# Two-layer transformer trunk: convolution, retention, sigmoid stick-breaking attention, squared-ReLU MLPs

A Trainium2 kernel in Tile, and a series of changes to it. Each change is traced through the code, then its result is given.

Weights stream in as units that `prepare` splits into rounded high and remainder parts, and `products` runs three matmuls per K-tile and output slice into PSUM. While a gemm runs, `between.step()` advances a list of generator chains and the fill `conv_all`, so retention, gating, convolution and attention work is emitted between matmuls. The first layer mixes a gated 31-tap convolution with four retention heads, and the second runs attention over eight head pairs by the step table `ATT`; an MLP follows each. Inside the manual-schedule regions each compute engine takes its instructions in the order the code emits them, and Tile adds the waits between engines and for the slots of each tag.

## The inputs

The reference program's inputs, by name, type and shape:

~~~text
x: float32 [1, 512, 1024]
meta: float32 [16, 1024]
norm_mix_g: float32 [2, 1024]
norm_mlp_g: float32 [2, 1024]
even_w_in: float32 [1, 1024, 5120]
even_ret_gn_g: float32 [1, 4, 256]
even_conv_w: float32 [1, 31, 1024]
even_conv_b: float32 [1, 1024]
even_conv_ln_g: float32 [1, 1024]
even_conv_ln_b: float32 [1, 1024]
even_w_out: float32 [1, 2048, 1024]
odd_w_qkv: float32 [1, 1024, 3072]
odd_q_norm_g: float32 [1, 64]
odd_k_norm_g: float32 [1, 64]
odd_w_o: float32 [1, 1024, 1024]
mlp_w1: float32 [2, 1024, 4096]
mlp_w2: float32 [2, 4096, 1024]
~~~

## The kernel

This version passes the check below.

~~~python
import math
from contextlib import ExitStack
import numpy as np
import concourse.bass as bass
import concourse.tile as tile
from concourse import mybir
from concourse._compat import with_exitstack
F32 = mybir.dt.float32
F32R = mybir.dt.float32r
BF16 = mybir.dt.bfloat16
AF = mybir.ActivationFunctionType
ALU = mybir.AluOpType
PSUM = bass.MemoryType.PSUM
P = 128
SEQ = 512
NMETA = 16
T = SEQ + NMETA
HT = T // 2
D = 1024
NK = D // P
DFF = 4 * D
TAPS = 31
TAS = [3, 3, 3, 4, 4, 5, 6, 6]
TAP = 0.69
WAIT = (2, 2, 1, 1)
LW = (4, 3)
CAP = 2
SD = 5
UP = 46
WARM, LAG, RK = 10, 2, 0
ZS, TS, VS = (0, 3, 5, 6), (9, 10, 11, 13), (16, 17)
KW, AW, VW = (3, 4), 11, 4
ES, MS = (25, 30), 22
ATT = {}
for a_ in range(2):
    for q_ in range(4):
        ATT.setdefault(12 * a_ + ZS[q_], []).append(("Z", a_, q_))
        ATT.setdefault(12 * a_ + TS[q_], []).append(("T", a_, 3 - q_))
    for i_, kb_ in enumerate(((3, 2), (1, 0))):
        ATT.setdefault(12 * a_ + VS[i_], []).append(("V", a_, kb_))
    ATT.setdefault(ES[a_], []).append(("E", a_))
ATT.setdefault(MS, []).append(("M",))
EPS = 1e-6
RH = 4
SBH = 16
PC_NORM = 0
PC_QN = PC_NORM + 4 * NK
PC_KN = PC_QN + 1
PC_CONVW = PC_KN + 1
PC_CONVB = PC_CONVW + NK * TAPS
PC_LNG = PC_CONVB + NK
PC_LNB = PC_LNG + NK
PC_GN = PC_LNB + NK
NPC = PC_GN + NK
CC_ID = 0
CC_ONE = CC_ID + P
CC_BLK = CC_ONE + P
CC_CAUS = CC_BLK + P
CC_COS = CC_CAUS + P
CC_SIN = CC_COS + T
CC_MASK = CC_SIN + T
CC_KDEC = CC_MASK + RH * P
CC_S = CC_KDEC + RH
CC_S2 = CC_S + RH
NCC = CC_S2 + RH
RET_LOGG = [math.log1p(-(2.0 ** (-5.0 - h))) for h in range(RH)]
RET_GC = [math.exp(P * lg) for lg in RET_LOGG]
DBG = None
KA = 6
def unit_order():
    units = []
    for j in range(NK):
        units += [("w_in", 0, 4096 + j * P), ("w_in", 0, 3072 + j * P)]
    for h in range(RH + 1):
        if h < RH:
            units += [("w_in", 0, 512 + h * P), ("w_in", 0, h * P)]
            units += [("w_in", 0, 1024 + h * 256 + e * P) for e in range(2)]
        if h > 0:
            units += [("w_in", 0, 2048 + (h - 1) * 256 + e * P) for e in range(2)]
    for part in range(2):
        units += [("w_out", part * D, m * P) for m in range(NK)]
    units += mlp_units(0)
    for p in range(8):
        units += [("w_qkv", 0, p * P), ("w_qkv", 0, D + p * P), ("w_qkv", 0, 2 * D + p * P)]
    units += [("w_oa", 0, m * P) for m in range(NK)]
    units += [("w_ob", KA * P, m * P) for m in range(0, NK, NK // (NK - KA))]
    units += mlp_units(1)
    return units
MLP_STEPS = [(1, 0), (1, 1), (2, 0), (1, 2), (2, 1), (1, 3), (2, 2), (2, 3)]
def mlp_units(layer):
    units = []
    for which, c in MLP_STEPS:
        for m in range(NK):
            if which == 1:
                units.append((f"w1_{layer}", 0, c * D + m * P))
            else:
                units.append((f"w2_{layer}", c * D, m * P))
    return units
@with_exitstack
def trunk(ctx, tc, xT, wts, par, con, out):
    nc = tc.nc
    pool = lambda name, **kw: ctx.enter_context(tc.tile_pool(name=name, **kw))
    cp = pool("const", bufs=1)
    wp = pool("wts", bufs=2)
    sp = pool("small", bufs=2)
    act = pool("act", bufs=1)
    def psums():
        st = ExitStack()
        return (st, st.enter_context(tc.tile_pool(name="pmm", bufs=2, space=PSUM, reuse_waits="tile")),
                st.enter_context(tc.tile_pool(name="pax", bufs=4, space=PSUM, reuse_waits="tile")))
    psum, pmm, pax = psums()
    pt = cp.tile([P, PC_CONVW], F32, name="pt")
    ca = cp.tile([P, CC_COS], F32, name="ca")
    ident = ca[:, CC_ID:CC_ID + P]
    ones = ca[:, CC_ONE:CC_ONE + P]
    col = lambda c: pt[:, c:c + 1]
    mcol = lambda c: ptm[:, c - PC_CONVW:c - PC_CONVW + 1]
    h = [act.tile([P, T], F32, name=f"h{m}") for m in range(NK)]
    state = {"unit": 0}
    order = unit_order()
    raws, ready = [], []
    def load(n=1):
        u = len(raws)
        raws.append(wp.tile([P, NK, P], F32, tag="raw", name=f"raw{u}", bufs=2))
        for i in range(n):
            ks = slice(i * NK // n, (i + 1) * NK // n)
            nc.sync.dma_start(raws[u][:, ks], wts[u, :, ks])
    def prepare(n=1):
        u = state["unit"]
        if u == len(order):
            return
        state["unit"] = u + 1
        if u == len(raws):
            load()
        raw = raws[u]
        hi = wp.tile([P, NK, P], F32R, tag="whi", name=f"whi{u}", bufs=3)
        lo = wp.tile([P, NK, P], F32R, tag="wlo", name=f"wlo{u}", bufs=3)
        att = order[u][0] in ("w_qkv", "w_oa")
        copy = nc.vector.tensor_copy if att or u == 0 else nc.scalar.copy
        eng = nc.gpsimd if 3 <= u < UP or att else nc.vector
        if eng is nc.vector:
            between.spent(1.1)
        ready.append((order[u][0], hi, lo))
        def part(i):
            ks = slice(i * NK // n, (i + 1) * NK // n)
            copy(hi[:, ks], raw[:, ks])
            eng.tensor_tensor(lo[:, ks], raw[:, ks], hi[:, ks].bitcast(F32), ALU.subtract)
        part(0)
        return lambda: [part(i) for i in range(1, n)]
    def weights(what, ahead=True):
        name, hi, lo = ready.pop(0)
        assert name == what, (name, what)
        if ahead:
            prepare()
        return hi, lo
    def two(ap):
        return ap.rearrange("p (a b) -> p a b", a=2)
    class Between:
        def __init__(self):
            self.chains, self.fill, self.left, self.put_off = [], None, 0.0, []
        def later(self, us, op, *args):
            self.put_off.append((us, op, args))
        def step(self, us=1.36):
            self.left += us
            late, self.put_off = self.put_off, []
            for chain in list(self.chains):
                took = next(chain, self)
                if took is self:
                    self.chains.remove(chain)
                elif took:
                    self.left += took[0] - took[1]
            for took, op, args in late:
                op(*args)
                self.left -= took
            self.left = min(self.left, CAP)
            while self.fill and self.left > 0:
                took = next(self.fill, None)
                if took is None:
                    break
                self.left -= took
        def spent(self, us):
            self.left -= us
        def chain_up(self):
            while self.chains or self.put_off:
                self.chains = [c for c in self.chains if next(c, self) is not self]
                late, self.put_off = self.put_off, []
                for _, op, args in late:
                    op(*args)
        def finish(self):
            self.chain_up()
            for _ in self.fill:
                pass
            self.fill = None
    between = Between()
    def products(ps, w, k, x, first, last):
        hi, lo = w
        for t, (a, b) in enumerate(((hi, x[0]), (hi, x[1]), (lo, x[0]))):
            for sl, p in ps:
                nc.tensor.matmul(p, a[:, k, :], b[:, sl], start=(first and t == 0), stop=(last and t == 2))
    def gemm(what, x, n, at=NK):
        w = weights(what)
        ps = pmm.tile([P, 2, 512], F32, tag="mm", name=f"mm{state['unit']}")
        width = HT if n == T else SEQ
        halves = [(slice(i * width, i * width + width), ps[:, i, :width]) for i in range(n // width)]
        for k in range(NK):
            if k == at:
                between.chain_up()
            products(halves, w, k, x[k], k == 0, k == NK - 1)
            if k % 2:
                between.step()
        return ps[:, :, :HT] if n == T else ps[:, 0, :SEQ]
    def v2(ap, n):
        return two(ap) if n == T else ap
    def new_set(pl, tag, name):
        return [
            (pl.tile([P, T], F32R, tag=f"{tag}h{k}", name=f"{name}h{k}"),
             pl.tile([P, T], F32R, tag=f"{tag}l{k}", name=f"{name}l{k}"))
            for k in range(NK)
        ]
    def split(dst, src, n):
        nc.scalar.copy(dst[0][:, :n], src)
        nc.vector.tensor_tensor(dst[1][:, :n], src, dst[0][:, :n].bitcast(F32), ALU.subtract)
    def split_g(dst, src, g, n):
        nc.scalar.activation(dst[0][:, :n], src, AF.Copy, scale=g)
        nc.vector.scalar_tensor_tensor(
            dst[1][:, :n], src, g, dst[0][:, :n].bitcast(F32), ALU.mult, ALU.subtract)
    class Sum:
        def __init__(self, name, n):
            self.acc, self.name, self.n, self.i = None, name, n, 0
        def add(self, src):
            if self.acc is None:
                self.acc = src
                return
            new = sp.tile([P, T], F32, tag="sum", name=f"{self.name}s{self.i}")
            self.i += 1
            nc.gpsimd.tensor_tensor(new[:, :self.n], self.acc, src, ALU.add)
            self.acc = new[:, :self.n]
        def total(self, dst, scale, bias=0.0, banks=None):
            w = HT if self.n == T else SEQ
            for hf in range(self.n // w):
                sl = slice(hf * w, hf * w + w)
                pool_, tag = banks or (pax, "ax")
                ps = pool_.tile([P, 512], F32, tag=tag, name=f"{self.name}ps{hf}")[:, :w]
                nc.tensor.matmul(ps, ones, self.acc[:, sl], start=True, stop=True)
                nc.vector.tensor_scalar(dst[:, sl], ps, scale, bias, ALU.mult, ALU.add)
    def square(src, n, name):
        sq = sp.tile([P, T], F32, tag="sq", name=name)
        nc.scalar.activation(sq[:, :n], src, AF.Square)
        return sq[:, :n]
    def rsqrt_table(y, t, xv):
        nc.scalar.activation(y, xv, AF.Abs_reciprocal_sqrt)
        nc.scalar.activation(t, y, AF.Square)
    def rsqrt_newton(y, t, xv):
        nc.vector.scalar_tensor_tensor(t, t, -0.5, xv, ALU.mult, ALU.mult)
        nc.vector.scalar_tensor_tensor(y, t, 1.5, y, ALU.add, ALU.mult)
    def rsqrt(dst, xv, shape, name, pl=None, tag="rs"):
        full = [P, shape[1]] if shape[1] < SEQ else [P, T]
        t = (pl or sp).tile(full, F32, tag=f"{tag}t", name=f"{name}t", bufs=1)[:, :shape[1]]
        rsqrt_table(dst, t, xv)
        rsqrt_newton(dst, t, xv)
    def rstd(sums, name, scaled=False, pl=None, tag="rb", banks=None):
        n = sums.n
        xv = sp.tile([P, T], F32, tag="xv", name=f"{name}xv", bufs=1)
        sums.total(xv, 1.0 / D, EPS, banks)
        rb = (pl or sp).tile([P, T], F32, tag=tag, name=f"{name}rb", bufs=1)
        rsqrt(rb[:, :n], xv[:, :n], [P, n], name)
        if scaled:
            nc.vector.tensor_scalar(xv[:, :n], xv[:, :n], EPS, None, ALU.mult)
            return rb, xv
        return rb
    def residual(what, x, n, norm=None, xset=None, name="", keep=True):
        s = Sum(name, n) if norm is not None else None
        for m in range(NK):
            ps = gemm(what, x, n)
            nc.vector.tensor_tensor(v2(h[m][:, :n], n), ps, v2(h[m][:, :n], n), ALU.add)
            if norm is not None:
                split_g(xset[m], h[m][:, :n], col(PC_NORM + norm * NK + m), n)
                s.add(square(h[m][:, :n], n, f"{name}q{m}"))
        return s
    poolA = ExitStack()
    actA = poolA.enter_context(tc.tile_pool(name="actA", bufs=1, reuse_waits="tile"))
    mix = ExitStack()
    mp = mix.enter_context(tc.tile_pool(name="mix", bufs=1, reuse_waits="tile"))
    mp2 = mix.enter_context(tc.tile_pool(name="mix2", bufs=2, reuse_waits="tile"))
    ctm = mp.tile([P, NCC - CC_COS], F32, name="ctm")
    ptm = mp.tile([P, NPC - PC_CONVW], F32, name="ptm")
    ct = lambda c, n=1: ctm[:, c - CC_COS:c - CC_COS + n]
    HW = T + TAPS - 1
    hdn = [mp.tile([P, HW], F32, name=f"hdn{j}") for j in range(NK)]
    setA = new_set(actA, "A", "xn")
    setB = new_set(act, "B", "og")
    engines = {nc.tensor.engine, nc.vector.engine, nc.scalar.engine, nc.gpsimd.engine}
    manual = ExitStack()
    manual.enter_context(tc.manual_schedule(engines=engines))
    oz = cp.tile([P, 2], F32, name="oz")
    warm, zero = oz[:, 0:1], oz[:, 1:2]
    nc.vector.memset(warm, 1.0)
    nc.vector.memset(zero, 0.0)
    nc.scalar.activation(warm, warm, AF.Abs_reciprocal_sqrt)
    idle = mp2.tile([P, T], F32, tag="rox", name="idle").bitcast(BF16)[:, :512]
    nc.vector.memset(idle, 0.0)
    ps = pax.tile([P, 512], F32, tag="ax", name="idle_ps")
    for _ in range(WARM):
        nc.tensor.matmul(ps, idle[:, :P], idle, start=True, stop=True)
    for j in range(NK):
        nc.gpsimd.memset(hdn[j][:, T:], 0.0)
    nc.sync.dma_start(pt, par[:, :PC_CONVW])
    nc.sync.dma_start(h[0], xT[0])
    load(2)
    for m in range(1, NK):
        if m == LAG + 1:
            load()
        nc.sync.dma_start(h[m], xT[m])
    nc.sync.dma_start(ca, con[:, :CC_COS])
    load()
    nc.sync.dma_start(ptm, par[:, PC_CONVW:])
    nc.sync.dma_start(ctm, con[:, CC_COS:])
    s = Sum("n0", T)
    ws, ps01 = [], []
    def open_block():
        ws.append(weights("w_in", False))
        ps = pmm.tile([P, 2, 512], F32, tag="mm", name=f"mm0_{len(ws)}")
        ps01.append((ps, [(slice(f * HT, f * HT + HT), ps[:, f, :HT]) for f in range(2)]))
    def follow(i, m):
        products(ps01[i][1], ws[i], m, setA[m], m == 0, m == NK - 1)
    def squared(m):
        sq = mp2.tile([P, T], F32, tag="qk"[m % 2] + "r", name=f"n0q{m}")
        if m % 2:
            nc.vector.tensor_tensor(sq, h[m], h[m], ALU.mult)
        else:
            nc.scalar.activation(sq, h[m], AF.Square)
        s.add(sq)
    for m in range(NK):
        if m == 0:
            rest = prepare(2)
            open_block()
        split_g(setA[m], h[m], col(PC_NORM + m), T)
        if m == 1:
            rest()
        if m:
            squared(m - 1)
        follow(0, m)
        if m == LAG:
            prepare()
            open_block()
            for k in range(m):
                follow(1, k)
        if m >= LAG:
            follow(1, m)
    squared(NK - 1)
    prepare()
    prepare()
    ysum = Sum("ys", T)
    gated_in = []
    def conv(j):
        x = hdn[j]
        tap = lambda s: mcol(PC_CONVW + j * TAPS + TAPS - 1 - s)
        acc = [mp2.tile([P, T], F32, tag=f"acc{e}", name=f"acc{j}_{e}", bufs=1) for e in range(3)]
        TA = TAS[j]
        def aside():
            nc.scalar.activation(acc[2], x[:, 0:T], AF.Identity, scale=tap(0), bias=mcol(PC_CONVB + j))
            for s in range(1, TA):
                yield
                t = mp2.tile([P, T], F32, tag="ctap", name=f"ctap{j}_{s}", bufs=1)
                nc.scalar.activation(t, x[:, s:s + T], AF.Copy, scale=tap(s))
                nc.gpsimd.tensor_tensor(acc[2], acc[2], t, ALU.add)
        side = aside()
        for s in range(TA, TAPS):
            a = acc[s % 2]
            if s < TA + 2:
                nc.vector.tensor_scalar(a, x[:, s:s + T], tap(s), None, ALU.mult)
            else:
                nc.vector.scalar_tensor_tensor(a, x[:, s:s + T], tap(s), a, ALU.mult, ALU.add)
            yield TAP
            if (s - TA) % SD == 1:
                next(side, None)
        for _ in side:
            pass
        nc.vector.tensor_tensor(x[:, :T], acc[0], acc[1], ALU.add)
        nc.gpsimd.tensor_tensor(x[:, :T], x[:, :T], acc[2], ALU.add)
        ysum.add(x[:, :T])
        yield TAP
    def wait(n):
        for _ in range(n):
            yield
    free = []
    def conv_all():
        for j in range(NK):
            while len(gated_in) <= j:
                yield None
            yield from conv(j)
        yield from wait(LW[0])
        mu = mp2.tile([P, T], F32, tag="ctap", name="mu", bufs=1)
        ysum.total(mu, 1.0 / D)
        yield 0.8
        s = Sum("ln", T)
        for j in range(NK):
            y = hdn[j][:, :T]
            nc.vector.tensor_tensor(y, y, mu, ALU.subtract)
            s.add(square(y, T, f"lnq{j}"))
            yield 0.65
            if j % 2:
                yield None
        yield from wait(LW[1])
        xv = sp.tile([P, T], F32, tag="xv", name="lnxv", bufs=1)
        s.total(xv, 1.0 / D, EPS)
        yield 0.8
        yield None
        rl = mp2.tile([P, T], F32, tag="acc2", name="lnrb", bufs=1)
        t = sp.tile([P, T], F32, tag="rst", name="lnt", bufs=1)
        rsqrt_table(rl, t, xv)
        yield from wait(2)
        rsqrt_newton(rl, t, xv)
        yield 1.4
        while not free:
            yield None
        sets = new_set(actA, "A", "cv")
        free.append(sets)
        sg = {}
        for j in range(NK + 3):
            if j >= 3:
                hi, lo = sets[j - 3]
                nc.vector.tensor_tensor(lo, hdn[j - 3][:, :T], hi.bitcast(F32), ALU.subtract)
                yield 0.65
            if 2 <= j < NK + 2:
                y = hdn[j - 2][:, :T]
                nc.vector.tensor_tensor(y, y, sg.pop(j - 2), ALU.mult)
                nc.scalar.copy(sets[j - 2][0], y)
                yield 0.65
            if j < NK:
                y = hdn[j][:, :T]
                sg[j] = mp2.tile([P, T], F32, tag=("acc0", "acc1", "sg")[j % 3], name=f"lsg{j}", bufs=1 + j % 3 // 2)
                nc.vector.tensor_tensor(y, y, rl, ALU.mult)
                nc.scalar.activation(sg[j], y, AF.Sigmoid, scale=mcol(PC_LNG + j), bias=mcol(PC_LNB + j))
                nc.gpsimd.tensor_scalar(y, y, mcol(PC_LNG + j), mcol(PC_LNB + j), ALU.mult, ALU.add)
                yield 0.65
            yield None
    def normed(parts, name):
        t = mp2.tile([P, T], F32, tag="xnf", name=name, bufs=1)
        for sl, ps in parts:
            v = (lambda x: two(x)) if sl.stop - sl.start == T else (lambda x: x)
            nc.vector.tensor_tensor(v(t[:, sl]), ps, v(rb0[:, sl]), ALU.mult)
        between.spent(0.65)
        return t
    whole = lambda ps: [(slice(0, T), ps)]
    def gate(j, parts):
        t = normed(parts, f"gt{j}")
        sg = mp2.tile([P, T], F32, tag="sg", name=f"sg{j}")
        nc.scalar.activation(sg, t, AF.Sigmoid)
        nc.gpsimd.tensor_tensor(sg, sg, rb0, ALU.mult)
        return sg
    def value(j, ps, sg):
        nc.vector.tensor_tensor(two(hdn[j][:, :T]), ps, two(sg), ALU.mult)
        gated_in.append(j)
        between.spent(0.65)
    w = weights("w_in", False)
    halves = [(slice(f * HT, f * HT + HT), pax.tile([P, 512], F32, tag="ax", name=f"mm2_{f}")[:, :HT]) for f in range(2)]
    for k in range(NK):
        products(halves, w, k, setA[k], k == 0, k == NK - 1)
        if k == RK:
            rb0 = rstd(s, "n0")
    v2d = lambda i: ps01[i][0][:, :, :HT]
    value(0, v2d(1), gate(0, whole(v2d(0))))
    prepare()
    sg = gate(1, halves)
    between.fill = conv_all()
    value(1, gemm("w_in", setA, T), sg)
    cos, sin = ct(CC_COS, T), ct(CC_SIN, T)
    for j in range(2, NK):
        sg = gate(j, whole(gemm("w_in", setA, T)))
        value(j, gemm("w_in", setA, T), sg)
        if j in (2, 3):
            t = (cos, sin)[j - 2]
            nc.gpsimd.tensor_tensor(t, t, rb0, ALU.mult)
    CH = [(512, 16), (384, P), (256, P), (128, P), (0, P)]
    def rotary(ps, name):
        xs = mp2.tile([P, T], F32, tag="rox", name=f"{name}x")
        r = mp2.tile([P, T], F32, tag=name[0] + "r", name=f"{name}r")
        nc.scalar.copy(two(xs[0:64, :]), ps[64:128])
        nc.scalar.copy(two(xs[64:128, :]), ps[0:64])
        nc.vector.tensor_tensor(two(r), ps, two(cos), ALU.mult)
        nc.gpsimd.tensor_tensor(xs, xs, sin, ALU.mult)
        nc.gpsimd.tensor_tensor(r, r, xs, ALU.add)
        between.spent(0.65)
        return r
    def head(hd):
        kr = rotary(gemm("w_in", setA, T), f"k{hd}")
        qr = rotary(gemm("w_in", setA, T), f"q{hd}")
        vt = []
        for e in range(2):
            pv = gemm("w_in", setA, T)
            v = mp2.tile([P, T], F32, tag=f"vT{e}", name=f"vT{hd}_{e}", bufs=1)
            nc.vector.tensor_tensor(two(v), pv, two(rb0), ALU.mult)
            vt.append(v)
            between.spent(0.65)
        between.chains.append(retention(hd, kr, qr, vt))
    held = {}
    def retention(hd, kr, qr, vt):
        yield from wait(2)
        kdec = ct(CC_KDEC + hd)
        mask = ct(CC_MASK + hd * P, P)
        mv = mp2.tile([P, 5, 2], F32, tag="mv", name=f"mv{hd}", bufs=2)
        nc.gpsimd.memset(mv, 1.0)
        os_ = []
        Pst = old = None
        for c in range(len(CH) + 1):
            if c < len(CH):
                c0, n = CH[c]
                cs = slice(c0, c0 + n)
                pv = pax.tile([P, 512], F32, tag="ax", name=f"pv{hd}_{c}")
                nc.tensor.matmul(pv[:n, 384:384 + n], kr[:, cs], qr[:, cs], start=True, stop=True)
                for e in range(2):
                    nc.tensor.transpose(pv[:n, e * P:(e + 1) * P], vt[e][:, cs], ident)
                nc.tensor.transpose(pv[:n, 2 * P:3 * P], kr[:, cs], ident)
                st = mp2.tile([P, P], F32, tag="st", name=f"st{hd}_{c}")
                nc.vector.tensor_tensor(st[:n, :n], pv[:n, 384:384 + n], mask[:n, :n], ALU.mult)
                vk = mp2.tile([P, 2 * P], F32, tag="vk", name=f"vk{hd}_{c}")
                nc.scalar.copy(vk[:n], pv[:n, :2 * P])
                kt = mp2.tile([P, P], F32, tag="kt", name=f"kt{hd}_{c}")
                nc.scalar.activation(kt[:n], pv[:n, 2 * P:3 * P], AF.Copy, scale=kdec[:n])
                new = cs, n, st, vk, kt
            if old:
                cs, n, st, vk, kt = old
                b = c - 1
                po = pax.tile([P, 512], F32, tag="ax", name=f"po{hd}_{b}")
                nc.tensor.matmul(po[:n, :256], st[:n, :n], vk[:n], start=True, stop=Pst is None)
                if Pst is not None:
                    nc.tensor.matmul(po[:n, :256], qr[:, cs], Pst, start=False, stop=True)
                if b < 4:
                    nc.tensor.matmul(po[:, 256:], kt[:n], vk[:n], start=True, stop=True)
                    st_ = mp2.tile([P, 256], F32, tag="P", name=f"P{hd}_{b}")
                    if Pst is None:
                        nc.vector.tensor_copy(st_, po[:, 256:])
                    else:
                        nc.vector.scalar_tensor_tensor(st_, Pst, RET_GC[hd], po[:, 256:], ALU.mult, ALU.add)
                    Pst = st_
                bs = mp2.tile([P, 6], F32, tag="bs", name=f"bs{hd}_{b}")
                nc.vector.bn_stats(bs[:n], po[:n, :256])
                nc.vector.bn_aggr(mv[:n, b, :], bs[:n])
                o = mp2.tile([P, 256], F32, tag=f"o{b}", name=f"o{hd}_{b}")
                nc.scalar.copy(o[:n], po[:n, :256])
                os_.append(o)
            old = new
            yield 1.7, 1.2
            yield from wait(WAIT[hd] - 1)
        sc = ct(CC_S + hd)
        sc2 = ct(CC_S2 + hd)
        xv = mp2.tile([P, 5], F32, tag="gxv", name=f"gxv{hd}")
        nc.vector.tensor_scalar(xv, mv[:, :, 1], sc2, EPS, ALU.mult, ALU.add)
        rs = mp2.tile([P, 5], F32, tag="grs", name=f"grs{hd}")
        t = mp2.tile([P, 5], F32, tag="gnt", name=f"gnt{hd}")
        rsqrt_table(rs, t, xv)
        yield 0, 0.1
        yield None
        rsqrt_newton(rs, t, xv)
        nc.vector.tensor_scalar(rs, rs, sc, None, ALU.mult)
        for c, (c0, n) in enumerate(CH):
            nc.vector.tensor_scalar(os_[c][:n], os_[c][:n], mv[:n, c, 0:1], rs[:n, c:c + 1], ALU.subtract, ALU.mult)
        yield 0, 2.2
        yield None
        held[hd] = os_
    def gating(hd):
        for e in range(2):
            t = normed(whole(gemm("w_in", setA, T)), f"rgt{hd}_{e}")
            sg = mp2.tile([P, T], F32, tag="sg", name=f"rsg{hd}_{e}")
            nc.scalar.activation(sg, t, AF.Sigmoid)
            g = mp2.tile([P, T], F32, tag="gs", name=f"gs{hd}_{e}")
            between.later(0.7, nc.vector.scalar_tensor_tensor, g, t, mcol(PC_GN + 2 * hd + e), sg, ALU.mult, ALU.mult)
            between.chains.append(gated(hd, e, g))
    def gated(hd, e, g):
        yield None
        while hd not in held:
            yield None
        es = slice(e * P, (e + 1) * P)
        px_ = pax.tile([P, 512], F32, tag="ax", name=f"px{hd}_{e}")
        pt_ = pax.tile([P, 512], F32, tag="ax", name=f"pt{hd}_{e}")
        for c, (c0, n) in enumerate(CH):
            d = px_[:, :NMETA] if c == 0 else pt_[:, c0:c0 + P]
            nc.tensor.transpose(d, held[hd][c][:n, es], ident[:n, :n])
        nc.vector.tensor_tensor(g[:, :SEQ], pt_, g[:, :SEQ], ALU.mult)
        nc.vector.tensor_tensor(g[:, SEQ:], px_[:, :NMETA], g[:, SEQ:], ALU.mult)
        hi, lo = setB[2 * hd + e]
        nc.scalar.copy(hi, g)
        between.later(0.65, nc.vector.tensor_tensor, lo, g, hi.bitcast(F32), ALU.subtract)
        yield 0.6, 0.8
    head(0)
    head(1)
    gating(0)
    head(2)
    gating(1)
    head(3)
    gating(2)
    gating(3)
    free.append(True)
    def plus(m, ps):
        nc.vector.tensor_tensor(two(h[m]), ps, two(h[m]), ALU.add)
        between.spent(0.65)
    for m in range(NK):
        plus(m, gemm("w_out", setB, T, NK - 2 if m == 0 else NK))
    between.finish()
    setC = free[1]
    setD = new_set(act, "B", "x1")
    s = residual("w_out", setC, T, 2, setD, "n1")
    manual.close()
    mix.close()
    if DBG:
        DBG("h_mix0", h)
    NQ, MW = 4, 32
    caus = cp.tile([P, P], BF16, name="caus")
    nc.vector.tensor_copy(caus, ca[:, CC_CAUS:CC_CAUS + P])
    idb = cp.tile([P, P], BF16, name="idb")
    nc.vector.tensor_copy(idb, ident)
    def mlp(layer, x, s, n, mine, after):
        rb = None
        with tc.tile_pool(name=f"mlp{layer}", bufs=1, reuse_waits="tile") as pl, tc.tile_pool(name=f"mlpt{layer}", bufs=2, reuse_waits="tile") as pt2:
            hid = {}
            res = None
            for which, c in MLP_STEPS:
                if which == 1:
                    hid[c] = new_set(*(mine if c % 2 == 0 else (pl, "C")), f"hid{layer}{c}")
                    for m in range(NK):
                        if rb is None:
                            early = [gemm(f"w1_{layer}", x, n)]
                            rb = rstd(s, f"m{layer}")
                        ps = early.pop(0) if early else gemm(f"w1_{layer}", x, n)
                        r = pt2.tile([P, T], F32, tag="r", name=f"r{layer}{c}{m}")[:, :n]
                        q = pt2.tile([P, T], F32, tag="q", name=f"q{layer}{c}{m}")[:, :n]
                        nc.vector.scalar_tensor_tensor(v2(r, n), ps, 0.0, v2(rb[:, :n], n), ALU.max, ALU.mult)
                        dh, dl = hid[c][m]
                        nc.scalar.activation(dh[:, :n], r, AF.Square)
                        nc.scalar.activation(q, r, AF.Square)
                        nc.vector.tensor_tensor(dl[:, :n], q, dh[:, :n].bitcast(F32), ALU.subtract)
                elif c < 3:
                    residual(f"w2_{layer}", hid[c], n)
                else:
                    res = after(hid[c])
        return res
    setE = None
    def after0(x):
        nonlocal setE
        setE = new_set(act, "B", "x2")
        return residual("w2_0", x, T, 1, setE, "n2")
    s = mlp(0, setD, s, T, (actA, "A"), after0)
    if DBG:
        DBG("h_l0", h)
    poolA.close()
    psum.close()
    att = ExitStack()
    ap1 = att.enter_context(tc.tile_pool(name="att1", bufs=1, reuse_waits="tile"))
    ap2 = att.enter_context(tc.tile_pool(name="att2", bufs=2, reuse_waits="tile"))
    attp = ExitStack()
    pat = attp.enter_context(tc.tile_pool(name="pat", bufs=3, space=PSUM, reuse_waits="tile"))
    ppo = attp.enter_context(tc.tile_pool(name="ppo", bufs=1, space=PSUM, reuse_waits="tile"))
    pqk = attp.enter_context(tc.tile_pool(name="pqk", bufs=4, space=PSUM, reuse_waits="tile"))
    manual = ExitStack()
    manual.enter_context(tc.manual_schedule(engines=engines))
    Eb = [ap1.tile([P, T - P * q], F32, name=f"E{q}") for q in range(NQ)]
    Wm = [ap1.tile([P, NQ, 2, 2 * MW], F32, name=f"Wm{b}") for b in range(2)]
    vT = ap1.tile([P, SEQ + 4 * MW], F32, name="vT")
    KQ = [256, 256, 384, 512]
    wTh = [ap1.tile([P, KQ[k]], F32R, name=f"wTh{k}") for k in range(4)]
    wTl = [ap1.tile([P, KQ[k]], F32R, name=f"wTl{k}") for k in range(4)]
    mT = ap1.tile([P, SEQ], F32R, name="mT")
    vm = [ap1.tile([P, 2, 2, 64], F32R, name=f"vm{b}") for b in range(2)]
    oT = [ap1.tile([P, SEQ], F32, name=f"oT{p}") for p in range(8)]
    e2t = ap1.tile([P, NQ, 2], F32, name="e2t")
    blk = ap1.tile([P, P], F32R, name="blk")
    def clear():
        nc.vector.tensor_copy(blk, ca[:, CC_BLK:CC_BLK + P])
        for q in range(NQ):
            nc.gpsimd.memset(Eb[q][:, 0:1], 1.0)
        nc.gpsimd.memset(vT[:, T:], 0.0)
        for t in (wTh[0][:, P:], wTl[0][:, P:], vm[0], vm[1]):
            nc.gpsimd.memset(t.bitcast(F32), 0.0)
        for t in Wm:
            nc.gpsimd.memset(t, 0.0)
    def gemm_parts(what, x, n, ks=range(NK), w=None, each=None):
        hi, lo, at = w or (*weights(what), 0)
        state["part"] = state.get("part", 0) + 1
        width = HT if n == T else SEQ
        parts = []
        for hf in range(n // width):
            ps = pqk.tile([P, 512], F32, tag="qk", name=f"qk{state['part']}_{hf}")
            parts.append((slice(hf * width, hf * width + width), ps[:, :width]))
        for i, k in enumerate(ks):
            products(parts, (hi, lo), at + i, x[k], i == 0, i == len(ks) - 1)
            between.step(0.68)
            if each:
                each(k)
        return parts
    def bank(name, tag="at"):
        return pat.tile([P, 512], F32, tag=tag, name=name)
    def queries(p):
        (_, ps), = gemm_parts("w_qkv", setE, SEQ)
        raw = sp.tile([P, T], F32, tag="sum", name=f"qraw{p}")[:, :SEQ]
        nc.scalar.copy(raw, ps)
        hl = ap1.tile([P, 2, SEQ], F32R, tag="qhl", name=f"qhl{p}")
        xv = ap2.tile([P, NQ, 2], F32, tag="qxv", name=f"qxv{p}")
        if p == 0:
            token_norm()
        def chain():
            nc.scalar.activation(hl[:, 0], raw, AF.Copy, scale=col(PC_QN))
            yield
            nc.vector.scalar_tensor_tensor(hl[:, 1], raw, col(PC_QN), hl[:, 0].bitcast(F32), ALU.mult, ALU.subtract)
            pq = bank(f"pq{p}")
            for q in range(NQ):
                nc.tensor.transpose(pq[:, q * P:(q + 1) * P], raw[:, q * P:(q + 1) * P], ident)
            sq = sp.tile([P, T], F32, tag="sq", name=f"qsq{p}")[:, :SEQ]
            nc.scalar.activation(sq, pq, AF.Square)
            yield from wait(2)
            nc.vector.tensor_reduce(xv, sq.rearrange("p (q a d) -> p q a d", q=NQ, a=2), mybir.AxisListType.X, ALU.add)
            nc.vector.scalar_tensor_tensor(xv, xv, 1.0 / 64, e2t, ALU.mult, ALU.add)
            Q2 = []
            for a in range(2):
                rows = slice(64 * a, 64 * a + 64)
                q2 = ap2.tile([P, 2, SEQ], F32R, tag=f"Q2{a}", name=f"Q2_{p}{a}")
                for hf in range(2):
                    nc.sync.dma_start(q2[64 * hf:64 * hf + 64].bitcast(F32), hl[rows].bitcast(F32))
                Q2.append(q2)
            got[p] = [Q2]
        between.chains.append(chain())
        return xv
    def keys(p, qxv):
        raw = sp.tile([P, T], F32, tag="sum", name=f"kraw{p}")
        xv = ap1.tile([P, T], F32, tag="hxv", name=f"kxv{p}")
        parts = gemm_parts("w_qkv", setE, T)
        for sl, ps in parts:
            nc.scalar.copy(raw[:, sl], ps)
        sq = sp.tile([P, T], F32, tag="sq", name=f"ksq{p}")
        sh = (ap1.tile([P, T], F32R, tag="hy", name=f"ksh{p}"), sp.tile([P, T], F32R, tag="rst", name=f"ksl{p}", bufs=1))
        nc.scalar.activation(sh[0], raw, AF.Square)
        nc.gpsimd.tensor_tensor(sq, raw, raw, ALU.mult)
        nc.gpsimd.tensor_tensor(sh[1], sq, sh[0].bitcast(F32), ALU.subtract)
        def chain():
            yield from wait(KW[0])
            for sl, ps in parts:
                pq = bank(f"pk{p}{sl.start}")[:, :HT]
                for i in range(2):
                    nc.tensor.matmul(pq, blk, sh[i][:, sl], start=(i == 0), stop=(i == 1))
                nc.vector.scalar_tensor_tensor(xv[:, sl], pq, 1.0 / 64, e2[:, sl], ALU.mult, ALU.add)
            qy = ap2.tile([P, NQ, 2], F32, tag="qy", name=f"qy{p}")
            qt = ap2.tile([P, NQ, 2], F32, tag="qt", name=f"qt{p}")
            rsqrt_table(qy, qt, qxv)
            y = ap1.tile([P, T], F32, tag="hy", name=f"ky{p}")
            t = sp.tile([P, T], F32, tag="rst", name=f"k{p}t", bufs=1)
            rsqrt_table(y, t, xv)
            yield from wait(KW[1])
            rsqrt_newton(qy, qt, qxv)
            ys = ap2.tile([P, 2, NQ, 2], F32, tag="qs", name=f"qs{p}")
            nc.vector.tensor_scalar(ys[:, 0], qy, -0.125, None, ALU.mult)
            nc.vector.tensor_scalar(ys[:, 1], qy, 0.125, None, ALU.mult)
            yield
            nc.vector.scalar_tensor_tensor(t, t, -0.5, xv, ALU.mult, ALU.mult)
            yield
            nc.vector.scalar_tensor_tensor(y, t, 1.5, y, ALU.add, ALU.mult)
            yield
            nc.vector.scalar_tensor_tensor(y, raw, col(PC_KN), y, ALU.mult, ALU.mult)
            hl = ap1.tile([P, 2, T], F32R, tag="khl", name=f"khl{p}")
            nc.scalar.copy(hl[:, 0], y)
            yield
            nc.vector.tensor_tensor(hl[:, 1], y, hl[:, 0].bitcast(F32), ALU.subtract)
            K2 = []
            for a in range(2):
                rows = slice(64 * a, 64 * a + 64)
                k2 = ap2.tile([P, T], F32R, tag=f"K2{a}", name=f"K2_{p}{a}")
                for hf in range(2):
                    nc.sync.dma_start(k2[64 * hf:64 * hf + 64].bitcast(F32), hl[rows, hf].bitcast(F32))
                K2.append(k2)
            got[p] += [K2, ys]
        between.chains.append(chain())
    def values(p):
        for sl, ps in gemm_parts("w_qkv", setE, T, each=done if p == 7 else None):
            nc.vector.tensor_tensor(vT[:, sl], ps, rb[:, sl], ALU.mult)
        nc.gpsimd.tensor_copy(vT[:, SEQ + MW:SEQ + 2 * MW], vT[:, SEQ:SEQ + MW])
        nc.gpsimd.tensor_copy(vT[:, SEQ + 2 * MW:], vT[:, SEQ:SEQ + 2 * MW])
        vs = ap2.tile([P, 4, 2, 2, 64], F32R, tag="vs", name=f"vs{p}")
        def chain():
            yield from wait(VW)
            pk = bank(f"pv{p}")
            for c in range(4):
                nc.tensor.transpose(pk[:, c * P:(c + 1) * P], vT[:, c * P:(c + 1) * P], ident)
            pk4 = pk.rearrange("p (c a d) -> p c a d", c=4, a=2)
            nc.scalar.copy(vs[:, :, :, 0, :], pk4)
            yield
            nc.vector.tensor_tensor(vs[:, :, :, 1, :], pk4, vs[:, :, :, 0, :].bitcast(F32), ALU.subtract)
            pm = bank(f"pm{p}")
            nc.tensor.transpose(pm[:, 0:P], vT[:, SEQ:], ident)
            m = vm[p % 2]
            for a in range(2):
                r = slice(64 * a, 64 * a + 64)
                src = pm[r, a * 64:(a + 1) * 64]
                nc.scalar.copy(m[r, a, 0, :], src)
            yield
            for a in range(2):
                r = slice(64 * a, 64 * a + 64)
                src = pm[r, a * 64:(a + 1) * 64]
                nc.vector.tensor_tensor(m[r, a, 1, :], src, m[r, a, 0, :].bitcast(F32), ALU.subtract)
        between.chains.append(chain())
        between.chains.append(attend(p, vs))
    got = {}
    def attend(p, vs):
        yield from wait(AW)
        while len(got.get(p, ())) < 3:
            yield
        Q2, K2, ys = got.pop(p)
        wm = Wm[p % 2]
        Ws = {}
        po = {}
        def Z(a, q):
            n = T - P * q
            nx = n - NMETA
            E = Eb[q]
            kp = ap2.tile([P, n], F32, tag=f"kp{q}", name=f"kp{p}{a}{q}", bufs=1)
            sg = ap2.tile([P, n], F32, tag=f"sp{q}", name=f"sp{p}{a}{q}")
            if q == 0:
                parts = [(0, HT, 0), (HT, HT, 0)]
            else:
                w = max(n, 256)
                parts = [(T - w, w, w - n)]
            off = 0
            for i, (k0, w, skip) in enumerate(parts):
                pz = bank(f"pz{p}{a}{q}{i}")
                for t in range(2):
                    nc.tensor.matmul(pz[:, :w], Q2[a][:, t, q * P:(q + 1) * P], K2[a][:, k0:k0 + w],
                                     start=(t == 0), stop=(t == 1 and i > 0))
                if i == 0:
                    nc.tensor.matmul(pz[:, skip:skip + P], idb, caus, start=False, stop=True)
                m = w - skip
                nc.scalar.activation(kp[:, off:off + m], pz[:, skip:w], AF.Sigmoid, scale=ys[:, 0, q, a:a + 1])
                nc.scalar.activation(sg[:, off:off + m], pz[:, skip:w], AF.Sigmoid, scale=ys[:, 1, q, a:a + 1])
                off += m
            yield
            nc.vector.tensor_tensor_scan(E[:, 1:n], kp[:, :n - 1], zero.to_broadcast([P, n - 1]), 1.0, ALU.mult, ALU.add)
            nc.vector.tensor_tensor(sg, sg, E, ALU.mult)
            twice = wm[:, q, a].rearrange("p (i m) -> p i m", i=2)[:, :, :NMETA]
            nc.gpsimd.tensor_copy(twice, sg[:, nx:n].unsqueeze(1).to_broadcast([P, 2, NMETA]))
            Ws[a, q] = sg
        def turn(a, kb):
            nq = (kb + 1) * P
            px = bank(f"pw{p}{a}{kb}")
            for q in range(kb + 1):
                nc.tensor.transpose(px[:, q * P:(q + 1) * P], Ws[a, q][:, (kb - q) * P:(kb - q + 1) * P], ident)
            nc.scalar.copy(wTh[kb][:, :nq], px[:, :nq])
            yield
            nc.vector.tensor_tensor(wTl[kb][:, :nq], px[:, :nq], wTh[kb][:, :nq].bitcast(F32), ALU.subtract)
        def V(a, kbs):
            if a not in po:
                po[a] = ppo.tile([P, 512], F32, tag="po", name=f"po{p}{a}")
            for kb in kbs:
                for t, wt in enumerate((wTh, wTl)):
                    nc.tensor.matmul(po[a][:, :KQ[kb]], vs[:, kb, a], wt[kb], start=(kb == 3 and t == 0), stop=False)
            yield
        def meta_turn():
            pm = bank(f"pmt{p}")
            for q in range(NQ):
                nc.tensor.transpose(pm[:, q * P:(q + 1) * P], wm[:, q], ident)
            nc.scalar.copy(mT, pm)
            yield
            for a in range(2):
                lo = slice(64 * a + MW, 64 * a + 2 * MW)
                nc.vector.tensor_tensor(mT[lo], pm[lo], mT[lo].bitcast(F32), ALU.subtract)
        def meta(a):
            nc.tensor.matmul(po[a], vm[p % 2][:, a], mT, start=False, stop=True)
            me, other = slice(64 * a, 64 * a + 64), slice(64 * (1 - a), 64 * (1 - a) + 64)
            tmp = ap2.tile([P, SEQ], F32, tag="otmp", name=f"otmp{p}{a}", bufs=1)
            nc.scalar.copy(tmp[me], po[a][other])
            yield
            nc.vector.tensor_tensor(oT[p][me], po[a][me], tmp[me], ALU.add)
        do = {"Z": Z, "T": turn, "V": V, "M": meta_turn, "E": meta}
        late = []
        for at in range(max(ATT) + 2):
            now = [do[what](*args) for what, *args in ATT.get(at, ())]
            for g in now:
                next(g)
            for g in late:
                next(g, None)
            late = now
            yield
    def token_norm():
        nonlocal rb, e2
        rb, e2 = rstd(s, "n2", True, banks=(pat, "at"))
        pe = bank("pe2")
        for q in range(NQ):
            nc.tensor.matmul(pe[:, q:q + 1], s.acc[:, q * P:(q + 1) * P], ones[:, 0:1], start=True, stop=True)
        for a in range(2):
            nc.vector.tensor_scalar(e2t[:, :, a], pe[:, :NQ], EPS / D, EPS * EPS, ALU.mult, ALU.add)
    setO = []
    def done(k):
        setO.append((act.tile([P, T], F32R, tag=f"Bh{k}", name=f"oSh{k}"), act.tile([P, T], F32R, tag=f"Bl{k}", name=f"oSl{k}")))
        if k < KA:
            hi, lo = (t[:, :SEQ] for t in setO[k])
            nc.vector.tensor_copy(hi, oT[k])
            nc.gpsimd.tensor_tensor(lo, oT[k], hi.bitcast(F32), ALU.subtract)
    rb = e2 = None
    clear()
    for p in range(8):
        keys(p, queries(p))
        values(p)
    for m in range(NK):
        (_, ps), = gemm_parts("w_oa", setO, SEQ, range(KA))
        nc.vector.tensor_tensor(h[m][:, :SEQ], ps, h[m][:, :SEQ], ALU.add)
    between.chain_up()
    for p in range(KA, 8):
        split(setO[p], oT[p], SEQ)
    manual.close()
    att.close()
    poolA = ExitStack()
    actA = poolA.enter_context(tc.tile_pool(name="actA", bufs=1, reuse_waits="tile"))
    setF = new_set(actA, "A", "x3")
    s = Sum("n3", SEQ)
    kb = NK - KA
    for m in range(NK):
        if m % (NK // kb) == 0:
            w = weights("w_ob")
        (_, ps), = gemm_parts("w_ob", setO, SEQ, range(KA, NK), (*w, m % (NK // kb) * kb))
        nc.vector.tensor_tensor(h[m][:, :SEQ], ps, h[m][:, :SEQ], ALU.add)
        split_g(setF[m], h[m][:, :SEQ], col(PC_NORM + 3 * NK + m), SEQ)
        s.add(square(h[m][:, :SEQ], SEQ, f"n3q{m}"))
    attp.close()
    psum, pmm, pax = psums()
    def after1(x):
        for m in range(NK):
            ps = gemm("w2_1", x, SEQ)
            nc.vector.tensor_tensor(h[m][:, :SEQ], ps, h[m][:, :SEQ], ALU.add)
            nc.sync.dma_start(out[m], h[m][:, :SEQ])
    mlp(1, setF, s, SEQ, (act, "B"), after1)
    poolA.close()
    psum.close()
    assert state["unit"] == len(order)
def constants():
    f = np.float32
    c = np.zeros((P, NCC), f)
    half = 64
    inv = (f(10000.0) ** (-np.arange(half, dtype=f) / f(half))).astype(f)
    pos = (639 - np.arange(T)).astype(f)
    ang = (inv[:, None] * pos[None, :]).astype(f).astype(np.float64)
    c[:, CC_COS:CC_COS + T] = np.concatenate([np.cos(ang), np.cos(ang)])
    c[:, CC_SIN:CC_SIN + T] = np.concatenate([-np.sin(ang), np.sin(ang)])
    i = np.arange(P, dtype=np.float64)
    for hd, lg in enumerate(RET_LOGG):
        m = np.where(i[:, None] >= i[None, :], np.exp(lg * i)[:, None], 0.0) * P ** -0.5
        c[:, CC_MASK + hd * P:CC_MASK + (hd + 1) * P] = m
        c[:, CC_KDEC + hd] = np.exp(lg * (P + i)) * P ** -0.5
        c[:, CC_S + hd] = np.exp(-lg * i)
        c[:, CC_S2 + hd] = np.exp(-2 * lg * i)
    c[:, CC_ID:CC_ID + P] = np.eye(P)
    c[:, CC_ONE:CC_ONE + P] = 1.0
    c[:, CC_BLK:CC_BLK + P] = np.kron(np.eye(2), np.ones((64, 64)))
    c[:, CC_CAUS:CC_CAUS + P] = np.where(i[None, :] > i[:, None], 0.0, -1e30)
    return c
def layout(x, meta, norm_mix_g, norm_mlp_g, even_w_in, even_ret_gn_g, even_conv_w, even_conv_b,
           even_conv_ln_g, even_conv_ln_b, even_w_out, odd_w_qkv, odd_q_norm_g, odd_k_norm_g,
           odd_w_o, mlp_w1, mlp_w2):
    a = lambda v: np.asarray(v)
    tok = np.concatenate([a(meta), a(x)[0]])[::-1]
    xT = np.ascontiguousarray(tok.T.reshape(NK, P, T))
    mats = {"w_in": a(even_w_in)[0], "w_out": a(even_w_out)[0], "w_qkv": a(odd_w_qkv)[0], "w_o": a(odd_w_o)[0]}
    for layer in range(2):
        mats[f"w1_{layer}"] = a(mlp_w1)[layer]
        mats[f"w2_{layer}"] = a(mlp_w2)[layer]
    order = unit_order()
    wts = np.empty((len(order), P, NK, P), np.float32)
    for u, (name, r, c) in enumerate(order):
        if name == "w_ob":
            kb = NK - KA
            m = mats["w_o"][r:, c:c + D // kb].reshape(kb, P, NK // kb, P)
            wts[u] = m.transpose(1, 2, 0, 3).reshape(P, NK, P)
        else:
            wts[u] = mats["w_o" if name == "w_oa" else name][r:r + D, c:c + P].reshape(NK, P, P).transpose(1, 0, 2)
    cols = lambda v: a(v).reshape(-1, NK, P).transpose(2, 0, 1).reshape(P, -1)
    par = np.concatenate([
        cols(norm_mix_g), cols(norm_mlp_g),
        np.concatenate([a(odd_q_norm_g)[0]] * 2)[:, None], np.concatenate([a(odd_k_norm_g)[0]] * 2)[:, None],
        a(even_conv_w)[0].reshape(TAPS, NK, P).transpose(2, 1, 0).reshape(P, -1),
        cols(even_conv_b), cols(even_conv_ln_g), cols(even_conv_ln_b), cols(even_ret_gn_g),
    ], axis=1)
    assert par.shape == (P, NPC)
    return {"xT": xT, "wts": wts, "par": np.ascontiguousarray(par), "con": constants()}
def build(arrays):
    import concourse.bacc as bacc
    nc = bacc.Bacc("TRN2", target_bir_lowering=False, num_devices=1)
    ins = {n: nc.dram_tensor(n, v.shape, F32, kind="ExternalInput").ap() for n, v in arrays.items()}
    out = nc.dram_tensor("out", (NK, P, SEQ), F32, kind="ExternalOutput").ap()
    with tile.TileContext(nc) as tc:
        trunk(tc, ins["xT"], ins["wts"], ins["par"], ins["con"], out)
    return nc
def kernel(**inputs):
    from concourse.bass_utils import run_bass_kernel_spmd
    arrays = layout(**inputs)
    nc = build(arrays)
    r = run_bass_kernel_spmd(nc, [arrays], core_ids=[0]).results[0]["out"]
    r = np.asarray(r).reshape(D, SEQ)
    return np.ascontiguousarray(r.T[::-1])[None]
~~~

## The check

Each version is built for the chip and then run in the instruction-level simulator with its race detector on. The run must end, and the outputs must be finite and agree with the reference within bounds. A version can fail by a data race (a PSUM bank conflict among them), a semaphore race, a deadlock, NaN or inf, wrong values, a read of memory that it has not written, or a refusal by the build. The simulator fills memory that was never written with NaN and refuses most reads of bytes that still belong to an earlier tile. Tile gives a tile its slot at its first write; tiles of one tag take their slots in the order in which the code first writes them, while other ready work may be reordered; a deadlock over slots is found when the kernel is built.

## Change 1, to the kernel above

~~~diff
--- before.py
+++ after.py
@@ -20,13 +20,13 @@
 NK = D // P
 DFF = 4 * D
 TAPS = 31
-TAS = [3, 3, 3, 4, 4, 5, 6, 6]
-TAP = 0.69
-WAIT = (2, 2, 1, 1)
+TAS = [2, 3, 3, 4, 4, 4, 4, 4]
+TAP = 0.67
+WAIT = (2, 2, 2, 1)
 LW = (4, 3)
 CAP = 2
-SD = 5
-UP = 46
+SD = 6
+UP = 50
 WARM, LAG, RK = 10, 2, 0
 ZS, TS, VS = (0, 3, 5, 6), (9, 10, 11, 13), (16, 17)
 KW, AW, VW = (3, 4), 11, 4
@@ -357,14 +357,7 @@
         tap = lambda s: mcol(PC_CONVW + j * TAPS + TAPS - 1 - s)
         acc = [mp2.tile([P, T], F32, tag=f"acc{e}", name=f"acc{j}_{e}", bufs=1) for e in range(3)]
         TA = TAS[j]
-        def aside():
-            nc.scalar.activation(acc[2], x[:, 0:T], AF.Identity, scale=tap(0), bias=mcol(PC_CONVB + j))
-            for s in range(1, TA):
-                yield
-                t = mp2.tile([P, T], F32, tag="ctap", name=f"ctap{j}_{s}", bufs=1)
-                nc.scalar.activation(t, x[:, s:s + T], AF.Copy, scale=tap(s))
-                nc.gpsimd.tensor_tensor(acc[2], acc[2], t, ALU.add)
-        side = aside()
+        side = list(range(TA))
         for s in range(TA, TAPS):
             a = acc[s % 2]
             if s < TA + 2:
@@ -372,10 +365,14 @@
             else:
                 nc.vector.scalar_tensor_tensor(a, x[:, s:s + T], tap(s), a, ALU.mult, ALU.add)
             yield TAP
-            if (s - TA) % SD == 1:
-                next(side, None)
-        for _ in side:
-            pass
+            if side and (s - TA) % SD == 1:
+                e = side.pop(0)
+                if e == 0:
+                    nc.scalar.activation(acc[2], x[:, 0:T], AF.Identity, scale=tap(0), bias=mcol(PC_CONVB + j))
+                    continue
+                t = mp2.tile([P, T], F32, tag="ctap", name=f"ctap{j}_{e}", bufs=1)
+                nc.scalar.activation(t, x[:, e:e + T], AF.Copy, scale=tap(e))
+                nc.gpsimd.tensor_tensor(acc[2], acc[2], t, ALU.add)
         nc.vector.tensor_tensor(x[:, :T], acc[0], acc[1], ALU.add)
         nc.gpsimd.tensor_tensor(x[:, :T], x[:, :T], acc[2], ALU.add)
         ysum.add(x[:, :T])
~~~

The change replaces the `aside` generator in `conv` with a list `side` popped inside the tap loop, and retunes `TAS`, `TAP`, `WAIT`, `SD` and `UP`. Two things are to be checked: whether every entry of `side` is popped before `acc[2]` is added into `x`, and whether `retention` for head 2 emits its last read of `vt` before `head(3)` writes the single-buffered `vT0` and `vT1`.

`side = list(range(TA))` holds TA entries. The loop runs s - TA from 0 to 30 - TA and pops one entry where `(s - TA) % SD == 1`. With `SD = 6` that is at 1, 7, 13, 19 and 25. For TA of 2, 3 and 4 the range ends at 28, 27 and 26, so each block has five chances to pop and `TAS` asks for four at most. Entry 0 comes off first and initialises `acc[2]`, and every tap reads `x` before `x[:, :T]` is overwritten. The list is empty when `acc[2]` is added.

`head(2)` appends its retention chain after its fourth gemm, and each `gemm` makes four steps. `gating(1)` takes 8 steps and the first three gemms of `head(3)` take 12, so `vT0` is written after step 20 and `vT1` after step 24. The chain yields twice, emits c = 0 at step 3 and, with `WAIT[2]` at 2, a further c every two steps. The last transposes of `vt[e]`, at c = 4, come at step 11. The reads of both single buffers are therefore emitted first, and Tile makes the new writes wait for them.

Verdict: it passes the check.

Result: the version passed the check.

## Change 2, on top of change 1

~~~diff
--- before.py
+++ after.py
@@ -20,13 +20,13 @@
 NK = D // P
 DFF = 4 * D
 TAPS = 31
-TAS = [2, 3, 3, 4, 4, 4, 4, 4]
-TAP = 0.67
-WAIT = (2, 2, 2, 1)
+TAS = [3, 3, 3, 4, 4, 5, 6, 6]
+TAP = 0.69
+WAIT = (2, 2, 1, 1)
 LW = (4, 3)
 CAP = 2
-SD = 6
-UP = 50
+SD = 5
+UP = 46
 WARM, LAG, RK = 10, 2, 0
 ZS, TS, VS = (0, 3, 5, 6), (9, 10, 11, 13), (16, 17)
 KW, AW, VW = (3, 4), 11, 4
@@ -732,8 +732,7 @@
             yield from wait(KW[0])
             for sl, ps in parts:
                 pq = bank(f"pk{p}{sl.start}")[:, :HT]
-                for i in range(2):
-                    nc.tensor.matmul(pq, blk, sh[i][:, sl], start=(i == 0), stop=(i == 1))
+                nc.tensor.matmul(pq, ca[:, CC_BLK:CC_BLK + P], sq[:, sl], start=True, stop=True)
                 nc.vector.scalar_tensor_tensor(xv[:, sl], pq, 1.0 / 64, e2[:, sl], ALU.mult, ALU.add)
             qy = ap2.tile([P, NQ, 2], F32, tag="qy", name=f"qy{p}")
             qt = ap2.tile([P, NQ, 2], F32, tag="qt", name=f"qt{p}")
@@ -829,8 +828,7 @@
             yield
             nc.vector.tensor_tensor_scan(E[:, 1:n], kp[:, :n - 1], zero.to_broadcast([P, n - 1]), 1.0, ALU.mult, ALU.add)
             nc.vector.tensor_tensor(sg, sg, E, ALU.mult)
-            twice = wm[:, q, a].rearrange("p (i m) -> p i m", i=2)[:, :, :NMETA]
-            nc.gpsimd.tensor_copy(twice, sg[:, nx:n].unsqueeze(1).to_broadcast([P, 2, NMETA]))
+            nc.gpsimd.tensor_copy(wm[:, q, a, :NMETA], sg[:, nx:n])
             Ws[a, q] = sg
         def turn(a, kb):
             nq = (kb + 1) * P
@@ -854,8 +852,8 @@
             nc.scalar.copy(mT, pm)
             yield
             for a in range(2):
-                lo = slice(64 * a + MW, 64 * a + 2 * MW)
-                nc.vector.tensor_tensor(mT[lo], pm[lo], mT[lo].bitcast(F32), ALU.subtract)
+                hi, lo = slice(64 * a, 64 * a + MW), slice(64 * a + MW, 64 * a + 2 * MW)
+                nc.vector.tensor_tensor(mT[lo], pm[hi], mT[hi].bitcast(F32), ALU.subtract)
         def meta(a):
             nc.tensor.matmul(po[a], vm[p % 2][:, a], mT, start=False, stop=True)
             me, other = slice(64 * a, 64 * a + 64), slice(64 * (1 - a), 64 * (1 - a) + 64)
~~~

The change restores the earlier schedule constants, sums key squares with one F32 matmul on `sq`, and writes meta weights once, deriving `mT[lo]` from the high rows. Two things are to be checked: whether `sq` still holds the pair's key squares when the `pq` matmuls read it, and whether the loop in `conv` pops all `TAS[j]` entries of `side` before `acc[2]` is used.

`sq` is written by GpSimd at the end of `keys(p)`, under a tag with two slots in `sp`. The chain yields `KW[0]` = 3 times, so both `pq` matmuls are emitted at its fourth step. The next tile of that tag belongs to the `queries(p + 1)` chain: 8 steps of `values(p)`, 8 of `queries(p + 1)`, then the chain's second step, 18 in all. `sq` still holds the key squares when it is read. The meta rows are sound too: `mT[lo]` is the remainder of the rows copied into `mT[hi]`.

In `conv` an entry of `side` is popped only where `(s - TA) % SD == 1`, with `SD = 5`. For j = 6 and 7, `TAS[j]` is 6, so s - TA runs from 0 to 24 and the test holds at 1, 6, 11, 16 and 21. Five pops take entries 0 to 4. Nothing after the loop drains the list, and the vector taps start at s = 6.

Entry 5 is left behind, so `x[:, 5:5 + T]` times `tap(5)` never enters `acc[2]`. Two blocks, 256 of the 1024 convolution channels, lose a tap, and the layer norm and `w_out` carry that error into every output.

Verdict: it gives wrong values.

Result: the version gave wrong values.

~~~text
output 0 (1, 512, 1024): relative error 7.837e-02 (under 2e-2 is asked for); farthest at (0, 305, 155): -139.10330200195312 for -222.9574432373047
~~~

## Change 3, on top of change 1

~~~diff
--- before.py
+++ after.py
@@ -20,17 +20,17 @@
 NK = D // P
 DFF = 4 * D
 TAPS = 31
-TAS = [2, 3, 3, 4, 4, 4, 4, 4]
-TAP = 0.67
-WAIT = (2, 2, 2, 1)
+TAS = [3, 3, 3, 4, 4, 5, 6, 6]
+TAP = 0.69
+WAIT = (2, 2, 1, 1)
 LW = (4, 3)
 CAP = 2
-SD = 6
-UP = 50
+SD = 5
+UP = 46
 WARM, LAG, RK = 10, 2, 0
 ZS, TS, VS = (0, 3, 5, 6), (9, 10, 11, 13), (16, 17)
 KW, AW, VW = (3, 4), 11, 4
-ES, MS = (25, 30), 22
+ES, MS = (23, 30), 23
 ATT = {}
 for a_ in range(2):
     for q_ in range(4):
@@ -829,8 +829,7 @@
             yield
             nc.vector.tensor_tensor_scan(E[:, 1:n], kp[:, :n - 1], zero.to_broadcast([P, n - 1]), 1.0, ALU.mult, ALU.add)
             nc.vector.tensor_tensor(sg, sg, E, ALU.mult)
-            twice = wm[:, q, a].rearrange("p (i m) -> p i m", i=2)[:, :, :NMETA]
-            nc.gpsimd.tensor_copy(twice, sg[:, nx:n].unsqueeze(1).to_broadcast([P, 2, NMETA]))
+            nc.gpsimd.tensor_copy(wm[:, q, a, :NMETA], sg[:, nx:n])
             Ws[a, q] = sg
         def turn(a, kb):
             nq = (kb + 1) * P
@@ -854,8 +853,8 @@
             nc.scalar.copy(mT, pm)
             yield
             for a in range(2):
-                lo = slice(64 * a + MW, 64 * a + 2 * MW)
-                nc.vector.tensor_tensor(mT[lo], pm[lo], mT[lo].bitcast(F32), ALU.subtract)
+                hi, lo = slice(64 * a, 64 * a + MW), slice(64 * a + MW, 64 * a + 2 * MW)
+                nc.vector.tensor_tensor(mT[lo], pm[hi], mT[hi].bitcast(F32), ALU.subtract)
         def meta(a):
             nc.tensor.matmul(po[a], vm[p % 2][:, a], mT, start=False, stop=True)
             me, other = slice(64 * a, 64 * a + 64), slice(64 * (1 - a), 64 * (1 - a) + 64)
~~~

The change restores the earlier tap and wait constants, puts `meta(0)` and `meta_turn` at step 23, and writes meta weights once, deriving `mT[lo]` from the high rows. Two things are to be checked: whether the loop in `conv` pops all `TAS[j]` entries of `side` before `acc[2]` is used, and whether `mT` is complete for the current pair when `meta(0)` reads it.

`side` in `conv` starts with `TAS[j]` entries and loses one wherever `(s - TA) % SD == 1`. With `SD = 5` and `TAS[6]` and `TAS[7]` at 6, s - TA runs from 0 to 24, which gives five pops, at 1, 6, 11, 16 and 21. Entry 5 stays in the list, so two blocks lose tap 5. That is a fault, but only of numbers: every byte it touches is defined, and it can show only when the outputs are compared after the run ends.

`ATT[23]` is filled in the order `("E", 0)`, `("T", 1, 1)`, `("M",)`, and `attend` advances its generators in that order. `meta(0)` emits its matmul on `mT` at its first `next`, before `meta_turn` emits `nc.scalar.copy(mT, pm)`; the remainder into `mT[lo]` is a step later still. `mT` has no other writer.

In pair 0 the PE thus reads `mT` before its first write, while those bytes belong to a tile of an earlier pool. The simulator stops at this read, long before any output could be compared. On a chip the product would use stale data.

Verdict: it reads memory that it has not written, or goes out of bounds.

Result: the version read memory that it had not written, or went out of bounds.

~~~text
RuntimeError: Attempt to read data for sbuf tensor mT_8564 (id: 948) accessed memory that's potentially conflicting with
  - hid02l5_6124 (line 217, id: 729)
~~~

## Change 4, to the kernel above

~~~diff
--- before.py
+++ after.py
@@ -735,8 +735,7 @@
             yield from wait(KW[0])
             for sl, ps in parts:
                 pq = bank(f"pk{p}{sl.start}")[:, :HT]
-                for i in range(2):
-                    nc.tensor.matmul(pq, blk, sh[i][:, sl], start=(i == 0), stop=(i == 1))
+                nc.tensor.matmul(pq, ca[:, CC_BLK:CC_BLK + P], sq[:, sl], start=True, stop=True)
                 nc.vector.scalar_tensor_tensor(xv[:, sl], pq, 1.0 / 64, e2[:, sl], ALU.mult, ALU.add)
             qy = ap2.tile([P, NQ, 2], F32, tag="qy", name=f"qy{p}")
             qt = ap2.tile([P, NQ, 2], F32, tag="qt", name=f"qt{p}")
~~~

The change sums the key squares with one F32 matmul of the `CC_BLK` block of `ca` and `sq`, in place of two F32R matmuls of `blk` and `sh`. Two things are to be checked: whether `sq` keeps its slot and the pair's squares until both `pq` matmuls have read it, and whether the `sh` tiles, no longer read by the matmuls, release the `hy` and `rst` slots for `y` and `t`.

`nc.gpsimd.tensor_tensor(sq, raw, raw, ALU.mult)` fills `sq` at the end of `keys(p)`, in one of the two `sq` slots of `sp`. The chain yields three times for `KW[0]` and emits both `pq` matmuls at its fourth step. The other user of the tag in the loop over pairs, the `queries` chain, had its reduction of pair p emitted at its own fourth step, inside the eight of `keys(p)`. Its next tile is first written 18 steps after `keys(p)`: 8 for `values(p)`, 8 for `queries(p + 1)`, and 2 in the chain. So `sq` keeps the pair's squares, and Tile makes the PE wait for the GpSimd write. The `CC_BLK` columns lie in `ca`, which is loaded up to `CC_COS`.

`sh[0]` takes the single `hy` slot; ACT writes it and GpSimd reads it for the subtraction. `sh[1]` takes the single `rst` slot and has one access, the GpSimd write. A tile is released when all of its accessors are done, read or not. Those accesses are emitted in `keys(p)`, before the chain's `rsqrt_table(y, t, xv)`, so `y` and `t` wait only for earlier work and get their slots.

Verdict: it passes the check.

Result: the version passed the check.
